# A change to a kernel

A Trainium2 kernel in Tile for eight cores. Each change is traced through the code before it is run; then its result is given, and at the end why.

## The inputs

From the reference program:

~~~python
D_MODEL = 1024
BATCH = 1
SEQ = 256
DEPTH = 2
POOL_WINDOWS = (2, 4, 8, 16)
N_POOL_GROUPS = 4
POOL_GROUP_DIM = 64
POOL_WIDTH = N_POOL_GROUPS * POOL_GROUP_DIM
DIFF_HEADS = 6
DIFF_HEAD_DIM = 64
DIFF_V_DIM = 2 * DIFF_HEAD_DIM
DIFF_QK = 2 * DIFF_HEADS * DIFF_HEAD_DIM
DIFF_WIDTH = DIFF_HEADS * DIFF_V_DIM
DIFF_QBLOCK = 128
CONV_CH = 256
CONV_WIDTH = 31
MOBA_HEADS = 6
MOBA_HEAD_DIM = 128
MOBA_WIDTH = MOBA_HEADS * MOBA_HEAD_DIM
MOBA_BLOCK = 256
MOBA_TOPK = 3
MOBA_QCHUNK = 16
MIX_WIDTH = POOL_WIDTH + DIFF_WIDTH
AB_IN = POOL_WIDTH + 2 * DIFF_QK + DIFF_WIDTH
CD_IN = 2 * CONV_CH + 3 * MOBA_WIDTH
D_FF = -(-8 * D_MODEL // (3 * 256)) * 256
N_AB = (DEPTH + 1) // 2
N_CD = DEPTH // 2
EPS = 1e-6
NEG = -1e30
kernel_name = "hybrid_pool_diffattn_conformer_moba_trunk"
_drawn_inputs = setup_float32
def setup_float32(seed: int = 0) -> dict:
    key = jax.random.key(0)
    ks = jax.random.split(key, 20)
    f32 = jnp.float32
    def nrm(k, shape, s):
        return jax.random.normal(k, shape, f32) * s
    return {
        "x": nrm(ks[0], (BATCH, SEQ, D_MODEL), 1.0),
        "norm_mix_g": 1.0 + nrm(ks[1], (DEPTH, D_MODEL), 0.02),
        "norm_ffn_g": 1.0 + nrm(ks[2], (DEPTH, D_MODEL), 0.02),
        "norm_final_g": 1.0 + nrm(ks[3], (D_MODEL,), 0.02),
        "ab_w_in": nrm(ks[4], (N_AB, D_MODEL, AB_IN), D_MODEL ** -0.5),
        "ab_w_out": nrm(ks[5], (N_AB, MIX_WIDTH, D_MODEL), MIX_WIDTH ** -0.5),
        "pool_w": nrm(ks[6], (N_AB, N_POOL_GROUPS, POOL_GROUP_DIM, POOL_GROUP_DIM), POOL_GROUP_DIM ** -0.5),
        "pool_scale": 1.0 + nrm(ks[7], (N_AB, POOL_WIDTH), 0.02),
        "diff_lambda": nrm(ks[8], (N_AB, 4, DIFF_HEAD_DIM), 0.1),
        "diff_subln_g": 1.0 + nrm(ks[9], (N_AB, DIFF_V_DIM), 0.02),
        "cd_w_in": nrm(ks[10], (N_CD, D_MODEL, CD_IN), D_MODEL ** -0.5),
        "cd_w_out": nrm(ks[11], (N_CD, MIX_WIDTH, D_MODEL), MIX_WIDTH ** -0.5),
        "conv_w": nrm(ks[12], (N_CD, CONV_WIDTH, CONV_CH), CONV_WIDTH ** -0.5),
        "conv_b": nrm(ks[13], (N_CD, CONV_CH), 0.02),
        "conv_ln_g": 1.0 + nrm(ks[14], (N_CD, CONV_CH), 0.02),
        "conv_ln_b": nrm(ks[15], (N_CD, CONV_CH), 0.02),
        "ffn_w_gate": nrm(ks[16], (DEPTH, D_MODEL, D_FF), D_MODEL ** -0.5),
        "ffn_w_up": nrm(ks[17], (DEPTH, D_MODEL, D_FF), D_MODEL ** -0.5),
        "ffn_w_down": nrm(ks[18], (DEPTH, D_FF, D_MODEL), D_FF ** -0.5),
    }
def setup_float32(seed=0):
    import zlib
    import numpy as np
    out = dict(_drawn_inputs(seed))
    spreads = {}
    factors = {'norm_ffn_g': 3.253,
     'norm_final_g': 3.013,
     'pool_scale': 7.182,
     'diff_subln_g': 3.933,
     'conv_b': 5.781,
     'conv_ln_g': 8.0,
     'conv_ln_b': 8.0}
    for name, (base, spread) in spreads.items():
        noise = np.random.default_rng([zlib.crc32(name.encode()), seed]).standard_normal(out[name].shape)
        drawn = base * np.exp(spread * noise) if base else spread * noise
        out[name] = __import__('jax').numpy.asarray(drawn.astype(out[name].dtype))
    for name, factor in factors.items():
        out[name] = (out[name] * factor).astype(out[name].dtype)
    return out
def setup_inputs():
    return {k: jnp.asarray(v).astype(jnp.bfloat16) for k, v in setup_float32(0).items()}
~~~

## The kernel

This version passes the check below.

~~~python
import numpy as np
import ml_dtypes
import concourse.bass as bass
from concourse import mybir
AF = mybir.ActivationFunctionType
ALU = mybir.AluOpType
AX = mybir.AxisListType
BF = mybir.dt.bfloat16
F32 = mybir.dt.float32
ALL = ("core_a", "core_b", "hbm")
EPS = 1e-6
WINDOWS = (2, 4, 8, 16)
def input_shard_spec():
    return {
        "ab_w_out": (None, None, ALL),
        "cd_w_out": (None, None, ALL),
    }
def _bf(a):
    return np.ascontiguousarray(a.astype(ml_dtypes.bfloat16))
def _consts():
    i = np.arange(128)
    ident = np.eye(128, dtype=np.float32)
    mask = np.where(i[None, :] <= i[:, None], 0.0, -1e30).astype(np.float32)
    c1 = _bf(np.concatenate([ident, mask], axis=1))
    bands = []
    s, t = i[:, None], i[None, :]
    for w in WINDOWS:
        inside = ((t - s) >= 0) & ((t - s) < w)
        first = np.where(inside, 1.0 / np.minimum(t + 1, w), 0.0) - ident
        own = np.where(inside, 1.0 / w, 0.0) - ident
        prev = np.where((t + 128 - s) < w, 1.0 / w, 0.0)
        bands += [first, own, prev]
    cband = _bf(np.concatenate(bands, axis=1))
    p, m = np.arange(128)[:, None], np.arange(64)[None, :]
    tok = (p % 16) == (m // 4)
    sel = [tok & (m % 4 == c) for c in range(4)] + [tok & (p // 16 == 2 * (m % 4) + e) for e in (0, 1)]
    pick = np.zeros((2, 2, 128, 94), np.float32)
    for j in range(94):
        for r in (0, 1):
            t = r * 64 + j - 30
            pick[r, int(t < 0), t % 128, j] = 1.0
    j = np.arange(64)
    same = (j[:, None] // 4 == j[None, :] // 4).astype(np.float32)
    spread = (np.arange(4)[:, None] == (j[None, :] % 4)).astype(np.float32)
    return dict(c1=c1, cband=cband, sel=_bf(np.concatenate(sel, axis=1).astype(np.float32)),
                pick=_bf(pick.transpose(2, 0, 1, 3).reshape(128, 376)), same=np.ascontiguousarray(same), spread=_bf(spread))
LAND = 0.72
START = (3.5, 4.3)
LOADED = {"win0": (6.45, 5.0), "wv0": (8.27, 0.0), "lam_r": (8.4, 0.0), "vr2": (8.5, 8.8), "bands": (0.0, 5.5), "pw": (0.0, 6.4), "xc": (8.8, 9.5)}
YIELD, AHEAD = 1.2, 40
RANKS = (((10, 10, 10, 10, 30, 10, 25, 45), (20, 20, 20, 20, 40, 20, 20, 20)),
         ((10, 10, 10, 10, 10, 10, 25, 45), (20, 20, 20, 20, 20, 20, 35, 20)))
AT = {"y0": (16.8, 21.1), "h0": (20.3, 25.9), "h0s": (20.3, 26.0), "r0": (29.2, 37.1),
      "n0": (31.9, 39.9), "n0s": (31.9, 40.4), "y1": (43.5, 52.3), "h1": (46.0, 55.0),
      "h1s": (46.0, 55.0), "r1": (55.8, 63.6)}
def kernel(tc, ins, outs):
    nc = tc.nc
    groups = [list(range(8))]
    pid = nc.partition_id()
    cst = {k: nc.inline_tensor(v, name="cst_" + k) for k, v in _consts().items()}
    x = ins["x"][0]
    out = outs[0][0]
    from contextlib import ExitStack
    with ExitStack() as es:
        pool = es.enter_context(tc.sbuf_pool(name="sbuf", bufs=1))
        psum = es.enter_context(tc.psum_pool(name="psum", bufs=1))
        names = ["y0", "h0", "r0", "n0", "y1", "h1"]
        land = {(n, X): pool.tile([128, 8, 128], BF, name=f"l_{n}_{X}") for n in names for X in (0, 1)}
        for X in (0, 1):
            land["o", X] = pool.tile([64, 8, 256], BF, name=f"l_o_{X}")
            land["e", X] = pool.tile([128, 128], BF, name=f"l_e_{X}")
            land["r1", X] = pool.tile([128, 1024], BF, name=f"l_r1_{X}")
            for n in ("h0", "n0", "h1"):
                land[n + "s", X] = pool.tile([128, 8, 1], F32, name=f"l_{n}s_{X}")
        land["first", 0] = pool.tile([128, 8, 1], F32, name="l_first")
        xt = [pool.tile([128, 1024], BF, name=f"x{X}") for X in (0, 1)]
        c1 = pool.tile([128, 256], BF, name="c1")
        vr = pool.tile([8, 128], BF, name="vr")
        nc.sync.dma_start(out=xt[0][:], in_=x[0:128, :])
        nc.scalar.dma_start(out=vr[:], in_=ins["norm_mix_g"][0].rearrange("(k p) -> k p", p=128))
        nc.scalar.dma_start(out=c1[:], in_=cst["c1"][:, :])
        nc.sync.dma_start(out=xt[1][:], in_=x[128:256, :])
        keys = list(land)
        with tc.collective(replica_groups=groups, shared_outs=[land[k][:] for k in keys], sems=len(keys)) as cc:
            sem = dict(zip(keys, cc.sems))
            order = {mybir.EngineType.PE, mybir.EngineType.Activation, mybir.EngineType.DVE, mybir.EngineType.Pool,
                     mybir.EngineType.SP}
            def prog(attn):
                with tc.manual_schedule(engines=order):
                    _role(nc, cc, sem, land, pool, psum, ins, cst, xt, c1, vr, x, out, pid, attn)
            with tc.If(pid >= 2) as arm:
                prog(True)
            with arm.Else():
                prog(False)
class _A:
    def __init__(self, ap, key):
        self.ap, self.key = ap, key
        self.dtype = ap.dtype
    @property
    def shape(self):
        return self.ap.shape
    def __getitem__(self, i):
        return _A(self.ap[i], self.key)
    def __getattr__(self, name):
        call = getattr(self.ap, name)
        return lambda *args, **kw: _A(call(*args, **kw), self.key)
def _raw(v):
    return v.ap if isinstance(v, _A) else v
class _Op:
    __slots__ = ("id", "eng", "dur", "reads", "writes", "emit", "est", "land", "mark", "rank")
class _Stream:
    def __init__(self, gen, rank):
        self.gen, self.pend, self.rank = gen, [], rank
class _Sched:
    def __init__(self):
        self.free, self.wrote, self.read, self.sent = {}, {}, {}, {}
        self.cur, self.n = None, 0
        self.hop, self.again = {}, {}
        self.marks, self.recent, self.gates = [], [], 0
        self.made, self.last = {}, []
        self.touch = {}
        self.pe = self.fill = None
        self.share = 0.0
    def add(self, eng, dur, writes, reads, emit, land=None, mark=None):
        op = _Op()
        op.id, op.eng, op.dur, op.emit, op.land = self.n, eng, dur, emit, land
        self.n += 1
        op.mark = mark
        op.rank = self.cur.rank if self.cur else 0
        op.writes, op.reads = set(writes), set(reads) - set(writes)
        if self.cur is None:
            self.place(op)
        else:
            self.cur.pend.append(op)
            for k in op.writes | op.reads:
                self.touch.setdefault(k, []).append(op)
    def lag(self, a, b):
        if b == "send":
            return 0.0
        return self.again.get(a, 0.0) if a == b else self.hop.get(a, 0.0)
    def ready(self, op, wrote, read):
        t = 0.0
        for k in op.reads | op.writes:
            w = wrote.get(k)
            if w is not None and (w[1] != op.eng or k in op.reads):
                t = max(t, w[0] + self.lag(w[1], op.eng))
        for k in op.reads | op.writes:
            if k in op.writes or str(k).startswith("bank"):
                for e, r in read.get(k, {}).items():
                    if e != op.eng:
                        t = max(t, r + self.lag(e, op.eng))
        return t
    def note(self, op, end, wrote, read):
        for k in op.writes:
            wrote[k] = (end, op.eng)
            read[k] = {}
        for k in op.reads:
            read[k] = dict(read.get(k, {}))
            read[k][op.eng] = max(read[k].get(op.eng, 0.0), end)
    def landing(self, op, end):
        if op.land is None:
            return end
        return max(end + LAND, AT.get(op.land[0], (0, 0))[op.land[1]])
    def queued(self, op):
        return self.free.get("dma", 0.0) if op.eng == "send" else self.free.get(op.eng, 0.0)
    def place(self, op):
        ready = self.ready(op, self.wrote, self.read)
        free = self.queued(op)
        if op.eng is self.pe and self.fill and ready - free > 0.4:
            for _ in range(min(int((ready - free - 0.1) * self.share / 0.25), 14)):
                self.fill()
        start = max(ready, free, op.est if op.eng == "dma" else 0.0)
        end = start + op.dur
        if op.mark is not None:
            self.recent.append((end, op.mark))
            for k in op.writes:
                self.made[k] = op.mark
        if op.eng == "dma":
            self.marks += [m for e, m in sorted(self.recent, key=lambda r: r[0]) if e <= start + 0.05]
            self.recent = [(e, m) for e, m in self.recent if e > start + 0.05]
        self.free["dma" if op.eng == "send" else op.eng] = end
        if op.eng == "send":
            self.sent[op.land] = end + LAND
            self.last += [self.made[k] for k in op.reads if k in self.made]
        self.note(op, end + 1.5 if op.eng == "dma" else self.landing(op, end), self.wrote, self.read)
        op.emit()
    def blocked(self, op):
        for k in op.reads | op.writes:
            for o in self.touch[k]:
                if o.id >= op.id:
                    break
                if k in o.writes or k in op.writes:
                    return True
        return False
    @staticmethod
    def burst(ops, gap):
        end = ops[0].est
        for op in ops:
            if op.est > end + gap:
                break
            end = op.est + op.dur
        return end
    def fits(self, t, mine, first):
        end = self.burst(mine, 0.02)
        late = end - first[0].est
        return late <= YIELD * max(self.burst(first, end - t) - t, 0.0)
    def due(self, op, t, heads):
        if any(o.eng != "dma" for k in op.writes for o in self.touch[k]):
            return True
        return not any(t - 0.2 < o.est < t + op.dur for h in heads for o in h.get("send", ()))
    def run(self, gens, loader):
        streams = [_Stream(g, 10 * i) for i, g in enumerate(gens)] + [_Stream(None, 100)]
        self.cur = streams[-1]
        for _ in loader:
            pass
        while True:
            for st in streams:
                while st.gen is not None and len(st.pend) < AHEAD:
                    self.cur, n = st, len(st.pend)
                    if next(st.gen, self) is self:
                        st.gen = None
                    if len(st.pend) == n:
                        break
                self.cur = None
            if not any(st.pend for st in streams):
                if all(st.gen is None for st in streams):
                    return
                continue
            wrote, read = dict(self.wrote), dict(self.read)
            heads, cands = [None] * len(streams), []
            for i, st in sorted(enumerate(streams), key=lambda s: s[1].gen is not None or s[0] < len(gens)):
                free, head = {}, {}
                for op in st.pend:
                    t = max(self.ready(op, wrote, read), free.get(op.eng, self.queued(op)))
                    op.est = t
                    free[op.eng] = t + op.dur
                    self.note(op, t + op.dur + 1.5 if op.eng == "dma" else self.landing(op, t + op.dur), wrote, read)
                    if op.eng not in head:
                        head[op.eng] = []
                        if not self.blocked(op):
                            cands.append((t, i, op))
                    head[op.eng].append(op)
                heads[i] = head
            now = min((t for t, _, op in cands if op.eng != "dma"), default=0.0)
            for i, (t, j, op) in enumerate(cands):
                if op.eng == "dma":
                    op.est = max(t, now)
                    cands[i] = (op.est, j, op)
            cands.sort(key=lambda c: (c[0], c[2].eng != "dma", c[2].rank))
            pick = None
            for t, i, op in cands:
                if op.eng == "send" or (self.due(op, t, heads) if op.eng == "dma" else all(self.fits(t, heads[i][op.eng], h[op.eng]) for h in heads
                                                                                          if op.eng in h and h[op.eng][0].rank < op.rank)):
                    pick = (i, op)
                    break
            i, op = pick or cands[0][1:]
            streams[i].pend.remove(op)
            for k in op.reads | op.writes:
                self.touch[k].remove(op)
            self.place(op)
def _size(v):
    n = 1
    for d in v.shape[1:]:
        n *= d
    return n
class _Timed:
    def __init__(self, sched, eng, kind):
        self.sched, self.eng, self.kind = sched, eng, kind
    def cost(self, name, out, args, kw):
        n = _size(out)
        if self.kind == "PE":
            return max(n, 2) * 0.000515 * (4 if args[0].dtype == F32 else 1)
        ins = [v for k, v in (*enumerate(args), *kw.items()) if isinstance(v, _A) and k != "accum_out"]
        big = [v for v in ins if _size(v) > 1]
        if self.kind == "ACT":
            return 0.052 + 0.00083 * n + 0.093 * (len(ins) - 1 + ("accum_out" in kw))
        if self.kind == "Pool":
            return 0.505 if kw.get("op") == ALU.pow else 0.05 + 0.002 * n
        if not ins:
            return 0.01 + 0.00104 * n
        if not big:
            return 0.07 + 0.06 * (len(ins) - (1 if name in ("tensor_scalar", "tensor_copy", "reciprocal") else 2) > 0)
        narrow = all(v.dtype == BF for v in ins[:1] + [out])
        psum = [v for v in big if str(v.key).startswith("bank")]
        per = 0.00104
        if name == "tensor_reduce":
            n = max(_size(v) for v in big)
        elif name in ("tensor_copy", "tensor_scalar"):
            if not any(v.dtype == F32 for v in psum):
                per = 0.00026 if narrow and not psum and name == "tensor_scalar" else 0.00052
        elif name == "tensor_tensor" and narrow and not psum and len(out.shape) == 2:
            per = 0.00052
        return 0.066 + per * n + 0.06 * (len(ins) - len(big))
    def __getattr__(self, name):
        call = getattr(self.eng, name)
        def timed(out, *args, **kw):
            dur = self.cost(name, out, args, kw)
            vals = [*args, *kw.values()]
            writes = [v.key for v in (out, kw.get("accum_out")) if v is not None]
            reads = [v.key for v in vals if isinstance(v, _A)]
            mark = None
            if not str(out.key).startswith("bank") and len(out.shape) == 2:
                mark = out[0:1, 0:min(8, out.shape[1])]
            self.sched.add(self.eng, dur, writes, reads,
                           lambda: call(_raw(out), *map(_raw, args), **{k: _raw(v) for k, v in kw.items()}), mark=mark)
        return timed
def _role(nc, cc, sem, land, pool, psum, ins, cst, xt, c1, vr, x, out, pid, attn):
    if not attn:
        pid = nc.s_assert_within(pid, 0, 1, skip_runtime_bounds_check_because="on cores 0 and 1 only")
    ck = _Sched()
    PE = _Timed(ck, nc.tensor, "PE")
    ck.hop = {nc.tensor: 0.197, nc.vector: 0.16, nc.scalar: 0.16, nc.gpsimd: 0.07}
    ck.again = {nc.vector: 0.06}
    mm, T = PE.matmul, PE.transpose
    ck.pe = nc.tensor
    ck.free[nc.tensor] = 1.6 if attn else 4.7
    ck.free["dma"] = 12.2 if attn else 11.0
    act = _Timed(ck, nc.scalar, "ACT").activation
    V = _Timed(ck, nc.vector, "DVE")
    G = _Timed(ck, nc.gpsimd, "Pool")
    nc.scalar.preload_act_table_set("exp_and_others")
    def sb(shape, dtype, name):
        if name in LOADED:
            ck.wrote[name] = (LOADED[name][0 if attn else 1], None)
        return _A(pool.tile(shape, dtype, name=name), name)
    banks = [[_A(psum.tile([128, 512], F32, name=f"bank{X}{i}"), f"bank{X}{i}") for i in range((4, 3)[X])] for X in (0, 1)]
    turn = [0, 0]
    def acc(X):
        turn[X] = (turn[X] + 1) % (len(banks[X]) - 1)
        return banks[X][turn[X] + 1]
    def tr(X):
        return acc(X)[:].bitcast(BF)
    def st(X):
        return banks[X][0]
    xt = [_A(t, f"x{X}") for X, t in enumerate(xt)]
    for X in (0, 1):
        ck.wrote[f"x{X}"] = (START[X], None)
    c1, vr = _A(c1, "c1"), _A(vr, "vr")
    land = {k: _A(t, k) for k, t in land.items()}
    idle = psum.tile([128, 512], F32, name="idle")
    ident, mask = c1[:, 0:128], c1[:, 128:256]
    def own(src):
        return src[:, bass.ds(pid * 128, 128)]
    def ld(dst, src, queue=nc.sync):
        if isinstance(dst, _A) and ck.cur is None:
            queue.dma_start(out=dst.ap, in_=src)
            return
        load = isinstance(dst, _A)
        def emit():
            if load:
                for m in ck.marks[-1:] + ck.last[-1:]:
                    ck.gates += 1
                    nc.sync.dma_start(out=pool.tile([1, m.shape[1]], m.dtype, name=f"gate{ck.gates}")[:], in_=m.ap)
                ck.marks.clear()
                ck.last.clear()
            nc.sync.dma_start(out=_raw(dst), in_=_raw(src))
        ck.add("dma", _size(dst) * 256 / (3.45e5 if dst.shape[-1] > 128 else 1.8e5) + 0.05 if load else 0.2, [dst.key] if load else [], [] if load else [src.key], emit)
    def rows(src, k0, k1):
        return src[k0 * 128:k1 * 128, :].rearrange("(k p) f -> p k f", p=128)
    w0, w1 = ins["ab_w_in"][0], ins["cd_w_in"][0]
    NW0 = 256 if attn else 128
    NW1 = 256 if attn else 512
    win = [sb([128, 8, NW0], BF, "win0"), sb([128, 8, NW1], BF, "win1")]
    if attn:
        wv = [sb([128, 8, 128], BF, f"wv{l}") for l in (0, 1)]
    def load_win(l, k0, k1, js=(0, 1, 2)):
        w = (w0, w1)[l]
        if not attn:
            ld(win[l][:, k0:k1, :], rows(own(w) if l == 0 else w[:, 0:512], k0, k1))
            return
        base = (256, 512)[l]
        for j in js:
            ld(wv[l][:, k0:k1, :] if j == 2 else win[l][:, k0:k1, j * 128:(j + 1) * 128], rows(w[:, bass.ds(pid * 128 + (base + j * 768 - 256), 128)], k0, k1))
    wo = [sb([128, 8, 128], BF, f"wo{l}") for l in (0, 1)]
    NF = 384 if attn else 256
    if attn:
        first_unit = nc.s_assert_within(pid * 384 - 256, 512, 2432, skip_runtime_bounds_check_because="on cores 2 to 7 only")
    else:
        first_unit = pid * 256
    def hidden(j, n):
        return bass.ds(first_unit + j, n)
    wg = [sb([128, 8, NF], BF, f"wg{l}") for l in (0, 1)]
    wu = [sb([128, 8, NF], BF, f"wu{l}") for l in (0, 1)]
    wd = [sb([128, NF // 128, 1024], BF, f"wd{l}") for l in (0, 1)]
    def load_wo(l):
        for k in (0, 4):
            ld(wo[l][:, k:k + 4, :], rows(ins[("ab_w_out", "cd_w_out")[l]][0], k, k + 4))
    def load_gu(t, name, l, k, n):
        ld(t[l][:, k:k + n, :], rows(ins[name][l][:, hidden(0, NF)], k, k + n))
    NV = 5 if attn else 73
    vr2 = sb([NV, 128], BF, "vr2")
    if attn:
        load_win(0, 0, 4, (0, 1))
        load_win(0, 4, 8, (0, 1))
        load_win(0, 0, 8, (2,))
        lam_r = sb([128, 256], BF, "lam_r")
        ld(lam_r[:], ins["diff_lambda"][0].flatten().partition_broadcast(128))
        ld(vr2[4:5, :], ins["diff_subln_g"][:, :])
    else:
        load_win(0, 0, 4)
        load_win(0, 4, 8)
        bands = sb([128, 2, 3, 128], BF, "bands")
        ld(bands[:], cst["cband"][:, bass.ds(pid * 768, 768)].rearrange("p (g k t) -> p g k t", g=2, k=3), nc.scalar)
        pw = sb([128, 128], BF, "pw")
        G.memset(pw[:], 0.0)
        for g in (0, 1):
            ld(pw[g * 64:(g + 1) * 64, g * 64:(g + 1) * 64], ins["pool_w"][0][bass.ds(pid * 2 + g, 1)].rearrange("a b c -> (a b) c"), nc.scalar)
        ld(vr2[11:73, :], ins["conv_w"][0].rearrange("a (k p) -> (a k) p", p=128))
        for r0, n in ((5, "conv_b"), (7, "conv_ln_g"), (9, "conv_ln_b")):
            ld(vr2[r0:r0 + 2, :], ins[n][:, :].rearrange("a (k p) -> (a k) p", p=128))
        ld(vr2[4:5, :], own(ins["pool_scale"]))
    ld(vr2[0:2, :], own(ins["norm_ffn_g"]))
    ld(vr2[2:4, :], own(ins["norm_mix_g"]))
    xc = sb([128, 2, 128], BF, "xc")
    ld(xc[:], own(x).rearrange("(k p) f -> p k f", p=128))
    load_wo(0)
    for k in (0, 4):
        load_gu(wg, "ffn_w_gate", 0, k, 4)
    sel = sb([128, 6, 64], BF, "sel")
    same = sb([64, 64], F32, "same")
    spread = sb([4, 64], BF, "spread")
    g4 = sb([4, 256], BF, "g4")
    ld(spread[:], cst["spread"][:, :])
    ld(g4[:], ins["norm_final_g"][:].rearrange("(c f) -> c f", f=256))
    def loader():
        for l in (0, 1):
            if l == 1:
                for k in range(0, 8, 4):
                    for j in range(3) if attn else (0,):
                        load_win(1, k, k + 4, (j,))
                        yield
                load_wo(1)
                yield
                for k in range(0, 8, 2):
                    load_gu(wg, "ffn_w_gate", 1, k, 2)
                    yield
            for k in range(0, 8, 2):
                load_gu(wu, "ffn_w_up", l, k, 2)
                yield
            for j in range(NF // 128):
                ld(wd[l][:, j, :], ins["ffn_w_down"][l][hidden(j * 128, 128), :])
                yield
        ld(same[:], cst["same"][:, :])
        ld(sel[:], cst["sel"][:, :].rearrange("p (c m) -> p c m", c=6))
        yield
    ones = sb([128, 128], BF, "ones")
    frow = sb([128, 512], BF, "frow")
    V.memset(ones[:], 1.0)
    V.memset(frow[:], 1.0)
    mhalf = sb([128, 1], F32, "mhalf")
    V.memset(mhalf[:], -0.5)
    identf = sb([128, 128], F32, "identf")
    vec = sb([128, 8], F32, "vec")
    vec2 = sb([128, NV], F32, "vec2")
    gf = sb([64, 256], F32, "gf")
    h = [sb([128, 128], F32, f"h{X}") for X in (0, 1)]
    if attn:
        qz = [sb([128, 2, 128], BF, f"qz{X}") for X in (0, 1)]
        for X in (0, 1):
            V.memset(qz[X][:], 0.0)
        gsub = sb([128, 1], F32, "gsub")
        nlam = sb([128, 1], F32, "nlam")
    else:
        pick = sb([128, 2, 94], BF, "pick")
        ld(pick[:], cst["pick"][:, bass.ds(pid * 188, 188)].rearrange("p (a b) -> p a b", a=2))
        diag = [sb([128, 36, 128], BF, "diag0"), sb([128, 26, 128], BF, "diag1")]
        wh = sb([128, 62], BF, "wh")
        centre = sb([128, 3, 128], BF, "centre")
        lnh = sb([128, 4], F32, "lnh")
        V.memset(centre[:], -1.0 / 256)
    def send(key, src, **pat):
        dst = land[key][:].ap
        def emit():
            inc = cc.remote_dma_broadcast_einops(dst, src.ap, remote_sem=sem[key], **pat)
            cc.wait_inc(sem[key], inc, acquire=[dst])
        ck.add("send", _size(src) * (256 if key[0] in ("r0", "r1", "e") else 2048) / 3.45e5 + 0.02, [land[key].key], [src.key], emit, land=key)
    def gather(n, X, src):
        send((n, X), src, repeat="R p f -> S p R f")
    ck.fill = lambda: nc.tensor.matmul(idle[:], ones.ap[:], frow.ap[:], start=True, stop=True)
    def fill():
        ck.add(nc.tensor, 0.25, [], ["ones", "frow"], ck.fill)
    gather("first", 0, mhalf[:, 0:1])
    def powh(m, tag):
        yield
        r = sb([128, 1], F32, tag)
        G.tensor_tensor(r[:], m, mhalf[:], op=ALU.pow)
        yield
        return r
    def setup():
        if attn:
            for _ in range(5):
                fill()
        vp = tr(0)
        T(vp[:, 0:8], vr[:], ident[0:8, 0:8])
        V.tensor_copy(vec[:], vp[:, 0:8])
        V.tensor_copy(identf[:], ident)
        yield
        if attn:
            lp = sb([128, 2, 64], F32, "lp")
            lr = lam_r[:].rearrange("p (a b c) -> p a b c", a=2, b=2)
            V.tensor_tensor(lp[:], lr[:, :, 0, :], lr[:, :, 1, :], op=ALU.mult)
            ls = sb([128, 2], F32, "ls")
            V.tensor_reduce(ls[:], lp[:], axis=AX.X, op=ALU.add)
            le = sb([128, 2], F32, "le")
            act(le[:], ls[:], AF.Exp)
            V.scalar_tensor_tensor(nlam[:], le[:, 1:2], -0.2, le[:, 0:1], op0=ALU.add, op1=ALU.subtract)
    def setup2(X):
        vp = tr(X)
        T(vp[:, 0:NV], vr2[:], ident[0:NV, 0:NV])
        V.tensor_copy(vec2[:], vp[:, 0:NV])
        yield
        for i in (0, 1):
            xcp = tr(X)
            T(xcp[:, 0:128], xc[:, i, :], ident)
            act(h[i][:], xcp[:, 0:128], AF.Copy)
        if attn:
            V.tensor_scalar(gsub[:], vec2[:, 4:5], 0.8, None, op0=ALU.mult)
            return
        V.tensor_copy(wh[:], vec2[:, 11:73])
        V.tensor_scalar(centre[:, 1, :], ident, -1.0 / 256, None, op0=ALU.add)
        V.tensor_scalar(lnh[:], vec2[:, 7:11], 0.5, None, op0=ALU.mult)
    ready = []
    def diags():
        while not ready:
            yield
        def some(eng, j, n):
            d, o = (diag[0], 0) if j < 36 else (diag[1], 36)
            eng.tensor_tensor(d[:, j - o:j - o + n, :], ident.unsqueeze(1).to_broadcast([128, n, 128]),
                              wh[:, j:j + n].unsqueeze(2).to_broadcast([128, n, 128]), op=ALU.mult)
        for i in range(13):
            some(G, 36 + 2 * i, 2)
            if i < 12:
                some(V, 3 * i, 3)
            yield
    def gains():
        gp = acc(1)
        mm(gp[0:64, 0:256], spread[:], g4[:], start=True, stop=True)
        act(gf[:], gp[0:64, 0:256], AF.Copy)
        yield
    kT, vS, qTs = {}, {}, [None, None]
    xT, uS = [None, None], [None, None]
    def publish(n, X, p, col, last=False):
        hg = sb([128, 128], BF, f"hg_{n}{X}")
        V.tensor_scalar(hg[:], p, vec2[:, col:col + 1], None, op0=ALU.mult)
        gather(n, X, hg[:])
        yield
        sq = sb([128, 128], BF, f"sq_{n}{X}")
        act(sq[:], p, AF.Square)
        yield
        ss = acc(X)
        mm(ss[:, 0:1], sq[:], ones[:, 0:1], start=True, stop=True)
        yield
        s1 = sb([128, 1], F32, f"ss_{n}{X}")
        V.tensor_copy(s1[:], ss[:, 0:1])
        gather(n + "s", X, s1[:])
        yield
        if last:
            hb = sb([128, 128], BF, f"hb{X}")
            act(hb[:], p, AF.Copy)
            yield
            t = tr(X)
            T(t[:, 0:128], hb[:], ident)
            yield
            hT = h[X] = sb([128, 128], BF, f"hT{X}")
            act(hT[:], t[:, 0:128], AF.Copy)
            send(("e", X), hT[:], rearrange="R (S t) f -> S (R t) f")
        else:
            V.tensor_copy(h[X][:], p)
    def half_rstd(n, X):
        j = sb([128, 8], F32, f"rj_{n}{X}")
        m = sb([128, 1], F32, f"rm_{n}{X}")
        V.tensor_scalar(j[:], land[n + "s", X][:].rearrange("p r b -> p (r b)"), 4.0 / 1024, 4.0 * EPS,
                        op0=ALU.mult, op1=ALU.add, accum_out=m[:])
        return (yield from powh(m[:], f"rr_{n}{X}"))
    def l0_pre(X):
        sq = sb([128, 1024], BF, f"xsq{X}")
        ss = sb([128, 1], F32, f"xss{X}")
        if X == 0:
            act(sq[:], xt[X][:], AF.Square, accum_out=ss[:])
        ta, tb = tr(X), tr(X)
        for k in range(8):
            t, i = (ta, k) if k < 5 else (tb, k - 5)
            T(t[:, i * 128:(i + 1) * 128], xt[X][:, k * 128:(k + 1) * 128], ident)
        o = xT[X] = sb([128, 8, 128], BF, f"xT{X}")
        V.tensor_tensor(o[:, 0:5, :], ta[:, 0:640].rearrange("p (k t) -> p k t", k=5),
                        vec[:, 0:5].unsqueeze(2).to_broadcast([128, 5, 128]), op=ALU.mult)
        for k in range(5, 8):
            act(o[:, k, :], tb[:, (k - 5) * 128:(k - 4) * 128], AF.Copy, scale=vec[:, k:k + 1])
        if X == 1:
            act(sq[:], xt[X][:], AF.Square, accum_out=ss[:])
        m = sb([128, 1], F32, f"xm{X}")
        V.tensor_scalar(m[:], ss[:], 1.0 / 1024, EPS, op0=ALU.mult, op1=ALU.add)
        return (yield from powh(m[:], f"xr{X}"))
    def qkv(X, src, l, rstd, qscale, kscale):
        w = win[l]
        p, pv = acc(X), acc(X)
        for k in range(8):
            mm(p[:, 0:256], src[:, k, :], w[:, k, 0:256], start=(k == 0), stop=(k == 7))
            if k % 4 == 3:
                yield
        def value():
            for k in range(8):
                mm(pv[:, 0:128], src[:, k, :], wv[l][:, k, :], start=(k == 0), stop=(k == 7))
        if l == 1:
            value()
            yield
        r = rstd if l == 0 else (yield from rstd)
        qk = sb([128, 256], BF, f"qk{l}{X}")
        V.tensor_scalar(qk[:], p[:, 0:256], r[:], kscale, op0=ALU.mult, op1=ALU.mult)
        yield
        v = vS[l, X] = sb([128, 128], BF, f"v{l}{X}")
        def value_out():
            if kscale == 1.0:
                act(v[:], pv[:, 0:128], AF.Copy, scale=r[:])
            else:
                V.tensor_scalar(v[:], pv[:, 0:128], r[:], kscale, op0=ALU.mult, op1=ALU.mult)
        if l == 1:
            value_out()
        tk = tr(X)
        T(tk[:, 0:128], qk[:, 128:256], ident)
        tq = tr(X)
        T(tq[:, 0:128], qk[:, 0:128], ident)
        yield
        kT[l, X] = sb([128, 128], BF, f"kT{l}{X}")
        V.tensor_copy(kT[l, X][:], tk[:, 0:128])
        if l == 1:
            qT = sb([128, 128], BF, f"qT{l}{X}")
            act(qT[:], tq[:, 0:128], AF.Copy, scale=qscale)
            qTs[X] = [qT[:]]
        else:
            for u in (0, 1):
                rs = slice(u * 64, (u + 1) * 64)
                act(qz[X][rs, u, :], tq[rs, 0:128], AF.Copy, scale=qscale)
            qTs[X] = [qz[X][:, u, :] for u in (0, 1)]
            yield
            value()
            yield
            value_out()
        yield
    def probs(X, subs, res):
        nk = 128 * (X + 1)
        while (2 - subs, 0) not in kT:
            yield
        ss = [acc(X) for _ in range(subs)]
        for u in range(subs):
            for kt in range(X + 1):
                o = ss[u][:, kt * 128:(kt + 1) * 128]
                if kt == X:
                    mm(o, ident, mask, start=True, stop=False)
                mm(o, qTs[X][u], kT[2 - subs, kt][:], start=(kt != X), stop=True)
        yield
        nm = sb([128, subs], F32, f"nm{subs}{X}")
        for u in reversed(range(subs)):
            V.tensor_reduce(nm[:, u:u + 1], ss[u][:, 0:nk], axis=AX.X, op=ALU.max, negate=True)
            yield
        for u in reversed(range(subs)):
            P = sb([128, nk], BF, f"P{subs}{u}{X}")
            sm = sb([128, 1], F32, f"sm{subs}{u}{X}")
            act(P[:], ss[u][:, 0:nk], AF.Exp, bias=nm[:, u:u + 1], accum_out=sm[:])
            res[:0] = [(P, sm)]
            yield
    def transposed(a, X, tag):
        n = X + 1
        t = tr(X)
        for j in range(n):
            T(t[:, j * 128:(j + 1) * 128], a[:, j * 128:(j + 1) * 128], ident)
        yield
        o = sb([128, n, 128], BF, tag)
        V.tensor_copy(o[:].rearrange("p a b -> p (a b)"), t[:, 0:n * 128])
        yield
        return o
    def l0_attn(X):
        r = yield from l0_pre(X)
        if X == 0:
            fill()
            fill()
            ck.share = 0.8
        yield from qkv(X, xT[X], 0, r, 0.125, 1.0)
        res = []
        yield from probs(X, 2, res)
        (P0, s0), (P1, s1) = res
        nk = 128 * (X + 1)
        ri = sb([128, 1], F32, f"ri{X}")
        V.reciprocal(ri[:], s1[:])
        c = sb([128, 1], F32, f"cc{X}")
        V.scalar_tensor_tensor(c[:], ri[:], nlam[:], s0[:], op0=ALU.mult, op1=ALU.mult)
        a = sb([128, nk], BF, f"a{X}")
        V.scalar_tensor_tensor(a[:], P1[:], c[:], P0[:], op0=ALU.mult, op1=ALU.add)
        e0 = sb([128, 1], F32, f"e0{X}")
        V.scalar_tensor_tensor(e0[:], s0[:], EPS, s0[:], op0=ALU.mult, op1=ALU.mult)
        yield
        aT = yield from transposed(a, X, f"aT0{X}")
        o = st(X)
        for kt in range(X + 1):
            mm(o[:, 0:128], aT[:, kt, :], vS[0, kt][:], start=(kt == 0), stop=(kt == X))
        yield
        sq = sb([128, 128], BF, f"osq{X}")
        ss = sb([128, 1], F32, f"oss{X}")
        act(sq[:], o[:, 0:128], AF.Square, accum_out=ss[:])
        yield
        m = sb([128, 1], F32, f"om{X}")
        V.tensor_scalar(m[:], ss[:], 1.0 / 128, e0[:], op0=ALU.mult, op1=ALU.add)
        if X == 0:
            yield from setup2(X)
        rr = yield from powh(m[:], f"orr{X}")
        yield
        y = sb([128, 128], BF, f"y{X}")
        V.tensor_scalar(y[:], o[:, 0:128], rr[:], None, op0=ALU.mult)
        yield
        t = tr(X)
        T(t[:, 0:128], y[:], ident)
        yield
        yT = sb([128, 128], BF, f"yT0{X}")
        V.tensor_scalar(yT[:], t[:, 0:128], gsub[:], None, op0=ALU.mult)
        gather("y0", X, yT[:])
    def l0_pool(X):
        r = yield from l0_pre(X)
        if X == 0:
            yield from setup2(X)
            ready.append(True)
        p = acc(X)
        for k in range(8):
            mm(p[:, 0:128], xT[X][:, k, :], win[0][:, k, :], start=(k == 0), stop=(k == 7))
        yield
        u = uS[X] = sb([128, 128], BF, f"u{X}")
        V.tensor_scalar(u[:], p[:, 0:128], r[:], None, op0=ALU.mult)
        yield
        while uS[0] is None:
            yield
        dT = st(X)
        for g in (0, 1):
            cols = slice(g * 64, (g + 1) * 64)
            if X == 0:
                mm(dT[cols, 0:128], uS[0][:, cols], bands[:, g, 0, :], start=True, stop=True)
            else:
                mm(dT[cols, 0:128], uS[0][:, cols], bands[:, g, 2, :], start=True, stop=False)
                mm(dT[cols, 0:128], uS[1][:, cols], bands[:, g, 1, :], start=False, stop=True)
        yield
        d = sb([128, 128], BF, f"dT{X}")
        V.tensor_copy(d[:], dT[:, 0:128])
        yield
        yp = acc(X)
        mm(yp[:, 0:128], pw[:], d[:], start=True, stop=True)
        yield
        yT = sb([128, 128], BF, f"yT0{X}")
        V.tensor_scalar(yT[:], yp[:, 0:128], vec2[:, 4:5], None, op0=ALU.mult)
        gather("y0", X, yT[:])
        ck.share = 0.8
    def out_proj(X, l):
        p = st(X)
        mm(p[:, 0:128], identf[:], h[X][:], start=True, stop=False)
        Y = land[f"y{l}", X]
        for k in range(8):
            if l == 1 and k < 2:
                rhs = Y[:, 0:2, k * 64:(k + 1) * 64]
                o = p[:, 0:128].rearrange("p (a b) -> p a b", a=2)
            else:
                rhs, o = Y[:, k, :], p[:, 0:128]
            mm(o, wo[l][:, k, :], rhs, start=False, stop=(k == 7))
        yield
        yield from publish(f"h{l}", X, p[:, 0:128], l, last=(l == 1))
    def ffn0(X, l=0):
        n = f"h{l}"
        H = land[n, X]
        g, u = acc(X), acc(X)
        for k in range(8):
            mm(g[:, 0:NF], H[:, k, :], wg[l][:, k, :], start=(k == 0), stop=(k == 7))
            if k % 4 == 3:
                yield
        rh = yield from half_rstd(n, X)
        r2 = sb([128, 1], F32, f"r2{l}{X}")
        V.scalar_tensor_tensor(r2[:], rh[:], 2.0, rh[:], op0=ALU.mult, op1=ALU.mult)
        for k in range(8):
            mm(u[:, 0:NF], H[:, k, :], wu[l][:, k, :], start=(k == 0), stop=(k == 7))
            if k % 4 == 3:
                yield
        yield
        th = sb([128, NF], BF, f"th{l}{X}")
        act(th[:], g[:, 0:NF], AF.Tanh, scale=rh[:])
        yield
        w = sb([128, NF], BF, f"fw{l}{X}")
        V.scalar_tensor_tensor(w[:], th[:], 1.0, g[:, 0:NF], op0=ALU.add, op1=ALU.mult)
        yield
        a = sb([128, NF], BF, f"fa{l}{X}")
        V.scalar_tensor_tensor(a[:], w[:], r2[:], u[:, 0:NF], op0=ALU.mult, op1=ALU.mult)
        yield
        t, t2 = tr(X), tr(X)
        for j in (0, 1):
            T(t[:, j * 128:(j + 1) * 128], a[:, j * 128:(j + 1) * 128], ident)
        if NF > 256:
            T(t2[:, 0:128], a[:, 256:384], ident)
        yield
        aT = sb([128, 3, 128], BF, f"faT{l}{X}")
        V.tensor_copy(aT[:, 0:2, :].rearrange("p a b -> p (a b)"), t[:, 0:256])
        if NF > 256:
            act(aT[:, 2, :], t2[:, 0:128], AF.Copy)
        yield
        nb = NF // 128
        part = sb([128, 8, 128], BF, f"part{l}{X}")
        pf = part[:].rearrange("p a b -> p (a b)")
        for c0, n in ((0, 512), (512, 256), (768, 256)):
            p = st(X) if c0 == 768 else acc(X)
            for cd in range(c0, c0 + n, 128):
                for j in range(nb):
                    mm(p[:, cd - c0:cd - c0 + 128], wd[l][:, j, cd:cd + 128], aT[:, j, :],
                       start=(j == 0), stop=(j == nb - 1))
            yield
            if c0 == 512:
                V.tensor_copy(pf[:, 512:768], p[:, 0:256])
            else:
                act(pf[:, c0:c0 + n], p[:, 0:n], AF.Copy)
            yield
        send(("r0", X), part[:], rearrange="R p S f -> S p R f")
    def ffn1(X, l=1):
        n = f"h{l}"
        H = land[n, X]
        N0 = NF - 128
        g, u = acc(X), acc(X)
        spare = st(X) if X else acc(X)
        def up(o, w, c, n, ks):
            for k in ks:
                mm(o[:, c:c + n], H[:, k, :], w[l][:, k, c:c + n], start=(k == 0), stop=(k == 7))
        def hidden(c, n):
            th = sb([128, n], BF, f"th{c}{l}{X}")
            act(th[:], g[:, c:c + n], AF.Tanh, scale=rh[:])
            yield
            w = sb([128, n], BF, f"fw{c}{l}{X}")
            V.scalar_tensor_tensor(w[:], th[:], 1.0, g[:, c:c + n], op0=ALU.add, op1=ALU.mult)
            yield
            V.scalar_tensor_tensor(a[:, c:c + n], w[:], r2[:], u[:, c:c + n], op0=ALU.mult, op1=ALU.mult)
            yield
        a = sb([128, NF], BF, f"fa{l}{X}")
        up(g, wg, 0, N0, range(4))
        yield
        up(g, wg, 0, N0, range(4, 8))
        rh = yield from half_rstd(n, X)
        r2 = sb([128, 1], F32, f"r2{l}{X}")
        V.scalar_tensor_tensor(r2[:], rh[:], 2.0, rh[:], op0=ALU.mult, op1=ALU.mult)
        up(u, wu, 0, N0, range(4))
        yield
        up(u, wu, 0, N0, range(4, 8))
        yield
        yield from hidden(0, N0)
        up(g, wg, N0, 128, range(8))
        yield
        up(u, wu, N0, 128, range(4))
        t, nb = spare[:].bitcast(BF), NF // 128
        for j in range(nb - 1):
            T(t[:, j * 128:(j + 1) * 128], a[:, j * 128:(j + 1) * 128], ident)
        up(u, wu, N0, 128, range(4, 8))
        yield
        yield from hidden(N0, 128)
        aT = sb([128, 3, 128], BF, f"faT{l}{X}")
        act(aT[:, 0:nb - 1, :].rearrange("p a b -> p (a b)"), t[:, 0:N0], AF.Copy)
        yield
        part = sb([128, 8, 128], BF, f"part{l}{X}")
        pf = part[:].rearrange("p a b -> p (a b)")
        p0, p1, p2 = (g if X else st(X), 0, 0, 512), (spare, 256, 512, 256), (u if X else g, 256, 768, 256)
        def down(piece, js):
            p, o, c0, n = piece
            for j in js:
                mm(p[:, o:o + n], aT[:, j, :], wd[l][:, j, c0:c0 + n], start=(j == 0), stop=(j == nb - 1))
        down(p1, range(nb - 1))
        yield
        t2 = u[:].bitcast(BF)
        T(t2[:, 0:128], a[:, N0:NF], ident)
        yield
        V.tensor_copy(aT[:, nb - 1, :], t2[:, 0:128])
        down(p0, range(nb - 1))
        yield
        down(p0, [nb - 1])
        yield
        act(pf[:, 0:512], p0[0][:, 0:512], AF.Copy)
        down(p1, [nb - 1])
        yield
        V.tensor_copy(pf[:, 512:768], spare[:, 256:512])
        down(p2, range(nb))
        yield
        act(pf[:, 768:1024], p2[0][:, 256:512], AF.Copy)
        yield
        send(("r1", X), pf, rearrange="R (S t) f -> S (R t) f")
    def reduce0(X):
        p = st(X)
        mm(p[:, 0:128], identf[:], h[X][:], start=True, stop=False)
        R = land["r0", X]
        for k in range(8):
            mm(p[:, 0:128], ident, R[:, k, :], start=False, stop=(k == 7))
        yield
        yield from publish("n0", X, p[:, 0:128], 3)
    def l1_attn(X):
        yield from qkv(X, land["n0", X], 1, half_rstd("n0", X), 128 ** -0.5, 2.0)
        res = []
        yield from probs(X, 1, res)
        ((P, sm),) = res
        ri = sb([128, 1], F32, f"ri1{X}")
        V.reciprocal(ri[:], sm[:])
        a = sb([128, 128 * (X + 1)], BF, f"a1{X}")
        V.tensor_scalar(a[:], P[:], ri[:], None, op0=ALU.mult)
        yield
        aT = yield from transposed(a, X, f"aT1{X}")
        o = st(X)
        for kt in range(X + 1):
            mm(o[:, 0:128], vS[1, kt][:], aT[:, kt, :], start=(kt == 0), stop=(kt == X))
        yield
        yT = sb([128, 128], BF, f"yT1{X}")
        V.tensor_copy(yT[:], o[:, 0:128])
        gather("y1", X, yT[:])
    glu = []
    def l1_conv(X):
        H = land["n0", X]
        w = win[1]
        bp, up = acc(X), acc(X)
        for p, c in ((bp, 256), (up, 0)):
            for k in range(8):
                mm(p[:, 0:256], H[:, k, :], w[:, k, c:c + 256], start=(k == 0), stop=(k == 7))
            yield
        r = yield from half_rstd("n0", X)
        th = sb([128, 256], BF, f"cth{X}")
        act(th[:], bp[:, 0:256], AF.Tanh, scale=r[:])
        yield
        sg = sb([128, 256], BF, f"csg{X}")
        V.tensor_scalar(sg[:], th[:], 1.0, r[:], op0=ALU.add, op1=ALU.mult)
        yield
        gl = sb([128, 256], BF, f"cgl{X}")
        V.tensor_tensor(gl[:], sg[:], up[:, 0:256], op=ALU.mult)
        yield
        while len(glu) < X:
            yield
        glu.append(gl)
        gt = acc(X)
        for c in (0, 1):
            for i in range(X, -1, -1):
                mm(gt[:, c * 94:(c + 1) * 94], glu[i][:, c * 128:(c + 1) * 128], pick[:, X - i, :], start=(i == X), stop=(i == 0))
        yield
        hg = sb([128, 2, 94], BF, f"chg{X}")
        V.tensor_copy(hg[:].rearrange("p a b -> p (a b)"), gt[:, 0:188])
        yield
        cp = [acc(X), acc(X)]
        for c in (0, 1):
            for j in range(31):
                i = 2 * j + c
                mm(cp[c][:, 0:64], diag[i >= 36][:, i - 36 * (i >= 36), :], hg[:, c, j:j + 64], start=(j == 0), stop=(j == 30))
        yield
        cb = sb([128, 2, 64], BF, f"cb{X}")
        act(cb[:, 0, :], cp[0][:, 0:64], AF.Identity, bias=vec2[:, 5:6])
        yield
        V.tensor_scalar(cb[:, 1, :], cp[1][:, 0:64], vec2[:, 6:7], None, op0=ALU.add)
        yield
        dp = acc(X)
        for c in (0, 1):
            mm(dp[0:64, 0:256], cb[:, c, :], centre[:, 1 - c:3 - c, :].rearrange("p a b -> p (a b)"), start=(c == 0), stop=(c == 1))
        yield
        dq = sb([64, 256], BF, f"cdq{X}")
        va = sb([64, 1], F32, f"cva{X}")
        act(dq[:], dp[0:64, 0:256], AF.Square, accum_out=va[:])
        dS = sb([64, 256], F32, f"cdS{X}")
        act(dS[:], dp[0:64, 0:256], AF.Copy)
        yield
        vm = sb([64, 1], F32, f"cvm{X}")
        V.tensor_scalar(vm[:], va[:], 1.0 / 256, EPS, op0=ALU.mult, op1=ALU.add)
        yield
        rs = sb([64, 1], F32, f"crs{X}")
        G.tensor_tensor(rs[:], vm[:], mhalf[0:64, :], op=ALU.pow)
        yield
        ds = sb([64, 64], F32, f"cds{X}")
        V.tensor_scalar(ds[:], identf[0:64, 0:64], rs[:], None, op0=ALU.mult)
        yield
        zp = [st(X), acc(X)]
        for c in (0, 1):
            mm(zp[c][:, 0:64], dS[:, c * 128:(c + 1) * 128], ds[:], start=True, stop=True)
        yield
        tz = sb([128, 2, 64], F32, f"ctz{X}")
        zh = sb([128, 2, 64], F32, f"czh{X}")
        for c in (0, 1):
            act(tz[:, c, :], zp[c][:, 0:64], AF.Tanh, scale=lnh[:, c:c + 1], bias=lnh[:, 2 + c:3 + c])
        for c in (1, 0):
            V.tensor_scalar(zh[:, c, :], zp[c][:, 0:64], lnh[:, c:c + 1], lnh[:, 2 + c:3 + c], op0=ALU.mult, op1=ALU.add)
        yield
        yT = sb([128, 128], BF, f"yT1{X}")
        fl = lambda t: t[:].rearrange("p a b -> p (a b)")
        V.scalar_tensor_tensor(yT[:], fl(tz), 1.0, fl(zh), op0=ALU.add, op1=ALU.mult)
        gather("y1", X, yT[:])
    def final(X):
        while X == 0 and "part11" not in ck.wrote:
            yield
        R = land["r1", X]
        p = st(X)
        for c in range(4):
            mm(p[0:64, 0:256], sel[:, c, :], R[:, c * 256:(c + 1) * 256], start=(c == 0), stop=False)
        for e in (0, 1):
            mm(p[0:64, e * 128:(e + 1) * 128], sel[:, 4 + e, :], land["e", X][:], start=False, stop=(e == 1))
        yield
        sq = sb([64, 256], F32, f"zsq{X}")
        ss = sb([64, 1], F32, f"zss{X}")
        act(sq[:], p[0:64, 0:256], AF.Square, accum_out=ss[:])
        yield
        tot = acc(X)
        mm(tot[0:64, 0:1], same[:], ss[:], start=True, stop=True)
        yield
        m = sb([64, 1], F32, f"zm{X}")
        V.tensor_scalar(m[:], tot[0:64, 0:1], 1.0 / 1024, EPS, op0=ALU.mult, op1=ALU.add)
        yield
        r = sb([64, 1], F32, f"zr{X}")
        G.tensor_tensor(r[:], m[:], mhalf[0:64, :], op=ALU.pow)
        yield
        o = sb([64, 256], BF, f"o{X}")
        V.scalar_tensor_tensor(o[:], p[0:64, 0:256], r[:], gf[:], op0=ALU.mult, op1=ALU.mult)
        gather("o", X, o[:])
        if not attn:
            ld(out[X * 128:(X + 1) * 128, :].flatten().rearrange("(R p f) -> p R f", R=8, p=64), land["o", X][:])
    def stream(X):
        rank = iter(RANKS[0 if attn else 1][X])
        def stage(g):
            ck.cur.rank = next(rank)
            return g
        yield from stage((l0_attn if attn else l0_pool)(X))
        yield from stage(out_proj(X, 0))
        if X == 1:
            yield from gains()
        yield from stage(ffn0(X))
        yield from stage(reduce0(X))
        yield from stage((l1_attn if attn else l1_conv)(X))
        yield from stage(out_proj(X, 1))
        yield from stage(ffn1(X))
        yield from stage(final(X))
    ck.run([setup(), stream(0), stream(1)] + ([] if attn else [diags()]), loader())
    import sys as _s; print("SENT", 2 if attn else 0, {f"{a}{b}": round(t+9,1) for (a,b),t in ck.sent.items()}, file=_s.stderr, flush=True)
~~~

## The check

Each version is built for the chip and then run in the instruction-level simulator with its race detector on. The run must end, and the outputs must be finite and agree with the reference within bounds. A version can fail by a data race, a semaphore race, a deadlock, NaN or inf, wrong values, a read of memory that it has not written, or a refusal by the build. The simulator fills memory that was never written with NaN and refuses most reads of bytes that still belong to an earlier tile. Tile gives a tile its slot at its first write; tiles of one tag take their slots in the order in which the code first writes them, while other ready work may be reordered; a deadlock over slots is found when the kernel is built.

## Change 1, to the kernel above

~~~diff
--- before.py
+++ after.py
@@ -51,8 +51,8 @@
 RANKS = (((10, 10, 10, 10, 30, 10, 25, 45), (20, 20, 20, 20, 40, 20, 20, 20)),
          ((10, 10, 10, 10, 10, 10, 25, 45), (20, 20, 20, 20, 20, 20, 35, 20)))
 AT = {"y0": (16.8, 21.1), "h0": (20.3, 25.9), "h0s": (20.3, 26.0), "r0": (29.2, 37.1),
-      "n0": (31.9, 39.9), "n0s": (31.9, 40.4), "y1": (43.5, 52.3), "h1": (46.0, 55.0),
-      "h1s": (46.0, 55.0), "r1": (55.8, 63.6)}
+      "n0": (31.9, 39.9), "n0s": (31.9, 40.4), "y1": (43.2, 52.8), "h1": (45.7, 55.8),
+      "h1s": (45.7, 55.8), "r1": (56.1, 64.4)}
 def kernel(tc, ins, outs):
     nc = tc.nc
     groups = [list(range(8))]
@@ -341,7 +341,7 @@
     ident, mask = c1[:, 0:128], c1[:, 128:256]
     def own(src):
         return src[:, bass.ds(pid * 128, 128)]
-    def ld(dst, src, queue=nc.sync):
+    def ld(dst, src, queue=nc.sync, behind=None):
         if isinstance(dst, _A) and ck.cur is None:
             queue.dma_start(out=dst.ap, in_=src)
             return
@@ -353,8 +353,10 @@
                     nc.sync.dma_start(out=pool.tile([1, m.shape[1]], m.dtype, name=f"gate{ck.gates}")[:], in_=m.ap)
                 ck.marks.clear()
                 ck.last.clear()
+            if behind is not None:
+                nc.sync.dma_start(out=pool.tile([1, 8], behind.dtype, name="gate")[:], in_=behind.ap[0:1, 0:8])
             nc.sync.dma_start(out=_raw(dst), in_=_raw(src))
-        ck.add("dma", _size(dst) * 256 / (3.45e5 if dst.shape[-1] > 128 else 1.8e5) + 0.05 if load else 0.2, [dst.key] if load else [], [] if load else [src.key], emit)
+        ck.add("dma", _size(dst) * 256 / (3.45e5 if dst.shape[-1] > 128 else 1.8e5) + 0.05 if load else 0.2, [dst.key] if load else [], [] if load else [src.key] + ([] if behind is None else [behind.key]), emit)
     def rows(src, k0, k1):
         return src[k0 * 128:k1 * 128, :].rearrange("(k p) f -> p k f", p=128)
     w0, w1 = ins["ab_w_in"][0], ins["cd_w_in"][0]
@@ -973,8 +975,7 @@
         zh = sb([128, 2, 64], F32, f"czh{X}")
         for c in (0, 1):
             act(tz[:, c, :], zp[c][:, 0:64], AF.Tanh, scale=lnh[:, c:c + 1], bias=lnh[:, 2 + c:3 + c])
-        for c in (1, 0):
-            V.tensor_scalar(zh[:, c, :], zp[c][:, 0:64], lnh[:, c:c + 1], lnh[:, 2 + c:3 + c], op0=ALU.mult, op1=ALU.add)
+            V.tensor_scalar(zh[:, 1 - c, :], zp[1 - c][:, 0:64], lnh[:, 1 - c:2 - c], lnh[:, 3 - c:4 - c], op0=ALU.mult, op1=ALU.add)
         yield
         yT = sb([128, 128], BF, f"yT1{X}")
         fl = lambda t: t[:].rearrange("p a b -> p (a b)")
@@ -1006,8 +1007,10 @@
         o = sb([64, 256], BF, f"o{X}")
         V.scalar_tensor_tensor(o[:], p[0:64, 0:256], r[:], gf[:], op0=ALU.mult, op1=ALU.mult)
         gather("o", X, o[:])
-        if not attn:
-            ld(out[X * 128:(X + 1) * 128, :].flatten().rearrange("(R p f) -> p R f", R=8, p=64), land["o", X][:])
+        if not attn and X == 1:
+            for Y in (0, 1):
+                ld(out[Y * 128:(Y + 1) * 128, :].flatten().rearrange("(R p f) -> p R f", R=8, p=64), land["o", Y][:],
+                   behind=None if Y else o)
     def stream(X):
         rank = iter(RANKS[0 if attn else 1][X])
         def stage(g):
~~~

### Trace

**Step 1. The hunks in order.**
- `AT`: six estimated landing times change for `y1`, `h1`, `h1s` and `r1`. They are read only in `landing`.
- `ld` gains `behind`. Its `emit` may now copy `behind.ap[0:1, 0:8]` into a new [1, 8] tile named `gate`, and `behind.key` joins the scheduler's read set.
- `l1_conv`: the `zh` writes move into the `tz` loop as index `1 - c`. This touches both `zp` banks, `lnh`, `tz` and `zh`.
- `final`: on cores 0 and 1 both output stores are now created in `final(1)`. Store Y=0 reads `land["o", 0]` with `behind=o`, and store Y=1 reads `land["o", 1]`. `final(0)` stores nothing.

**Step 2. `AT`.** The values enter `max(end + LAND, AT...)` and so move `est` and the pick order. Real ordering comes from `cc.wait_inc` and from dependencies traced in emission order. A changed estimate alone cannot drop a wait, provided that the emission order respects the data. Steps 5 to 7 test that condition.

**Step 3. The `l1_conv` loop.**
- Trip c=0: `act` reads `zp[0]` with `lnh[:, 0:1]` and `lnh[:, 2:3]`. V reads `zp[1]` with `lnh[:, 1:2]` and `lnh[:, 3:4]`, and writes `zh[:, 1, :]`.
- Trip c=1: `act` reads `zp[1]`. V reads `zp[0]` with `lnh[:, 0:1]` and `lnh[:, 2:3]`, and writes `zh[:, 0, :]`.

The old code used columns c and 2+c for each c, so the columns match. Each bank is read by ScalarE and VectorE, and the Trainium skill states that two engines on one bank × quadrant collide even when both only read. Tile serializes a same-bank pair of two engines within a tensor, so each pair gets an order. Both halves of `zh` are written before the final `scalar_tensor_tensor`. Closed.

**Step 4. `ld` with `behind`.** `o` is a [64, 256] BF `_A` with key `o1`. The gate copy is [1, 8] BF to [1, 8] BF, SBUF to SBUF, with no cast, and so is legal on `nc.sync`. The name `gate` does not clash with `gate1`, `gate2` and so on. `dst` is a plain AP, so `load` is False, the cost is 0.2, the write set is empty and the reads are `("o", 0)` and `"o1"`. The row 0 bytes it reads are written by the `scalar_tensor_tensor` just before. The gate delays by `o1` only; it says nothing about `("o", 0)`.

**Step 5. Who creates the operations on `("o", 0)`, and when?** The writer is `gather("o", 0, ...)` in `final(0)`, which starts with `while X == 0 and "part11" not in ck.wrote: yield`. `ck.wrote["part11"]` is set only in `place`, through `note`, when the first write of `part11` is placed. That write is `act(pf[:, 0:512], ...)` in `ffn1(1)`.

Is store Y=0 created before that? On cores 0 and 1, NF=256 and nb=2. Stream 1's operations after that `act` number:
- `ffn1` tail: 1 matmul (`down(p1, [nb - 1])`), 1 copy, 2 matmuls (`p2`), 1 `act`, 1 send, which makes 6;
- `final(1)`: 6 matmuls, 1 `act`, 1 matmul, V, G, V, 1 send, which makes 12;
- 2 stores.

That is 20, under `AHEAD = 40`. `run` keeps calling `next` while `len(st.pend) < AHEAD`, and `final(1)` has no wait on `part11` (the test needs X == 0). Every segment of this tail adds an operation, so no empty yield stops the fill. The heads are per engine in stream order and the `act` needs its matmuls placed, so few earlier operations remain pending. Stream 1's generator is therefore exhausted, with both stores in `pend`, before `part11` is placed. Store Y=0 has a lower `id` than the gather of `("o", 0)`.

**Step 6. What does `blocked` do with that pair?** `touch[("o", 0)]` is [store Y=0, gather].
- For the store, the first entry is itself, so `o.id >= op.id` breaks at once and `("o", 0)` does not hold it. `"o1"` holds it only until the writer of `o1` is placed.
- For the gather, the first entry is the store, with a lower id, and `k in op.writes` is true. The gather is blocked until the store is removed.

So could lower `est` values let the gather go first? No: a blocked operation never enters `cands`, and the fallback `cands[0]` also draws from there. The order is fixed: the store is emitted, then the gather. The scheduler takes the late store for a read of old contents.

**Step 7. What the machine sees on cores 0 and 1.** Emission order is: `o1` written, gate DMA, store of `out[0:128]` from `land["o", 0]`, and only later `cc.remote_dma_broadcast_einops(...)` with `cc.wait_inc(sem["o", 0], inc, acquire=[dst])`. That `wait_inc` is the only acquire of those bytes, and it follows the read. No earlier line writes `land["o", 0]`.

Cores 2 to 7 create no store, so they broadcast their parts of `("o", 0)` into cores 0 and 1 as soon as their own `o0` is ready. Nothing orders those remote writes with the store's read. The gate only waits for this core's `o1`, and says nothing about `("o", 0)`. Also, core 0's own share is sent after its store, and core 1's likewise, so those parts can still be unwritten NaN when the store reads.

**Step 8. Remaining places.** Store Y=1 follows the gather of `("o", 1)` in the same stream with a lower gather id, so it stays behind its `wait_inc`. No cycle appears: `o1` does not depend on `("o", 0)`, so the store can be placed and then the gather. The SBUF growth is one tiny tile.

**Step 9. Weighing.** The misplaced store is certain on every schedule of this generator. Two symptoms compete: an unordered read against the peers' remote writes, and a read of memory not yet written, from shares not yet sent. The peers' writes are unordered whatever the timing, and the race detector likely meets that during the run, before any output comparison. A data race is forecast first.

Verdict before the run: it fails with a data race (chance of passing: 7 in 100).

### Result

The version failed with a data race.

~~~text
concourse.bass_interp.WorkerRaceCondition: Worker process crashed during simulation: 1 (exit code 1), 2 (exit code 1)
Worker 1 raised bass_rust.RaceCondition: Multi-core race on l_o_0_119: prior op issued by core 2, current op issued by core 0 (detected on core 0)
READ(l_o_0_119) without proper synchronization with prior op WRITE(l_o_0_119) that updates collective_12_88 to 2, but this READ only waited on collective_12_88 >= 0. The current op is SDMA packets on HWDGE queue of SP (qSPDynamicHW) engines 0,1,2,3,4,5,6,7,8,9,10,11,12,13,14,15 (#66 on engine 0).
Prior Instruction I-1087 :  PL RemoteDMABroadcastHostgenTriggerAnt wait:S[DVE_88]>=104 out=[dt.bfloat16@l_o_0_119_set:[[2048, 64], [1, 2048]]] in=[dt.bfloat16@o0_1062_set:[[256, 64], [1, 256]]] contiguous_bytes=512 remote_sem=113 remote_sem_name=collective_12_88 local_sem_update=SyncUpdate(sync_type='semaphore', id=126, ant_name='DMAHOSTGEN0_88', update_mode='sem-add-imm', update_value=16, update_reg=None) src_stride_d=0 src_stride_i=262144 src_stride_j=0 dst_stride_s=512 dst_stride_i=262144 dst_stride_j=0 dim_i=64 dim_j=1 dst_shared=False cce=0 cce_dtype=0 replica_group_size=8 port_peer_only= [cut]
Current Instruction I-2086 :  SP DMACopy wait:S[DMAHW7_88]>=144 out=[dt.bfloat16@out_set:[[256, 64], [16384, 8], [1, 256]]] in=[dt.bfloat16@l_o_0_119_set:[[2048, 64], [256, 8], [1, 256]]] queue=qSPDynamicHW mode=Copy oob_is_err=True cce_op=AluOpType.bypass single_packet=False ant_dge_precooked=False  update:S[DMAHW7_88]+=16 layer=timed_kernel
Prior Instruction Traceback:
File "kernel.py", line 92, in kernel
prog(True)
File "kernel.py", line 90, in prog
_role(nc, cc, sem, land, pool, psum, ins, cst, xt, c1, vr, x, out, pid, attn)
File "kernel.py", line 1029, in _role
ck.run([setup(), stream(0), stream(1)] + ([] if attn else [diags()]), loader())
File "kernel.py", line 260, in run
self.place(op)
~~~

## Trying a fix

Steps 5 to 7 found this: core 0's current `I-2086` reads `l_o_0_119` at `collective_12_88 >= 0`, unordered with core 2's prior `I-1087`, which raises it to 2. The repair must create store Y=0 only after the `("o", 0)` gather and its `wait_inc` have been emitted.

~~~diff
--- before.py
+++ after.py
@@ -1009,4 +1009,6 @@
         gather("o", X, o[:])
         if not attn and X == 1:
+            while ("o", 0) not in ck.wrote:
+                yield
             for Y in (0, 1):
                 ld(out[Y * 128:(Y + 1) * 128, :].flatten().rearrange("(R p f) -> p R f", R=8, p=64), land["o", Y][:],
~~~

`ck.wrote` gains `("o", 0)` in `place`, which emits that gather before any generator resumes, so the store then waits for the full count. An endless loop is the new risk, but `final(0)` waits only for `part11`, placed from stream 1's pending operations before the stores. Both stores and the gate stay late. A fault hidden behind the early race, or in the altered `AT` order, remains possible but unlikely. Chance of passing: 92 in 100.

The patched version passed the check.

The pass confirms that store Y=0 now follows its acquire, and that the wait ends; the patched version was not run on a chip. It cures the fault and gives up no part of the change. "must create store Y=0 only after" emission is too strong: creating it after the gather is created would do, since `blocked` holds the store until the gather is placed. The `AT` and `zh` hunks were not tested alone.

## Why change 1 failed

The deciding rule is that of `cc.wait_inc`: of this core's accesses to the buffers in `acquire=`, only those after it wait for the count. The inverted order comes from the code. In the kernel before the change, each `final(X)` on cores 0 and 1 created its own store right after its own gather.

On a chip the harm is real (not run): the store can copy `land["o", 0]` to `out[0:128]` before all eight shares land.

The trace in hindsight. The forecast was right, and for the real cause. Steps 5 and 6 decided it, and the count of 20 operations in step 5 holds when recounted.

One count in step 1 is false: the `AT` hunk changes eight numbers, a pair under each of `y1`, `h1`, `h1s` and `r1`, not six. Nothing later rests on that count.

The result settles the doubt of step 9, race or unwritten read first: the detector stopped at a peer's unordered write. The unwritten read of step 7 was not reached. The patched version has neither, since its store follows the acquire. That earlier pending operations in stream 1 stay few was argued, not counted; the reported wait for no count agrees with it.

To carry over. When a read of a collective's landing buffer is moved to another generator, check that the operation holding its `wait_inc` acquire is created before the read, because this scheduler takes creation order as data order; a gate on a different tile does not replace the acquire.
